# A change to a kernel

A Trainium2 kernel in raw Bass. Each change is traced through the code before it is run; then its result is given, and at the end why.

## The inputs

From the reference program:

~~~python
D_MODEL = 1024
BATCH = 1
SEQ = 256
DEPTH = 1
A_HEADS = 8
A_HEAD_DIM = 64
A_WIDTH = A_HEADS * A_HEAD_DIM
MOBA_BLOCK = 256
MOBA_TOPK = 3
MOBA_Q_CHUNK = 32
REL_BUCKETS = 32
REL_MAX_DIST = 128
B_HEADS = 8
B_HEAD_DIM = 64
B_WIDTH = B_HEADS * B_HEAD_DIM
DECAY_LORA = 64
AAA_LORA = 64
GATE_LORA = 160
GN_EPS = 64e-5
COL_A = 3 * A_WIDTH
COL_B = 3 * B_WIDTH + DECAY_LORA + AAA_LORA + GATE_LORA
COL_G = 2 * D_MODEL
TOTAL_IN = COL_A + COL_B + COL_G
PEER_HEADS = 8
PEER_NKEYS = 128
PEER_EXPERTS = PEER_NKEYS * PEER_NKEYS
PEER_TOPK = 16
PEER_QDIM = 256
PEER_HALF = PEER_QDIM // 2
PEER_CHUNK = 128
RMS_EPS = 1e-6
NEG = -1e30
kernel_name = 'moba_rwkv7_peer_hybrid'
_drawn_inputs = setup_inputs
def setup_inputs(seed: int = 0) -> dict:
    key = jax.random.key(seed)
    ks = jax.random.split(key, 26)
    f32 = jnp.float32
    L = DEPTH
    def nrm(k, shape, scale):
        return jax.random.normal(k, shape, f32) * scale
    ratio = jnp.arange(B_WIDTH, dtype=f32) / (B_WIDTH - 1)
    return {
        'x': nrm(ks[0], (BATCH, SEQ, D_MODEL), 1.0),
        'norm1_g': 1.0 + nrm(ks[1], (L, D_MODEL), 0.02),
        'w_in': nrm(ks[2], (L, D_MODEL, TOTAL_IN), D_MODEL ** -0.5),
        'rwkv_mu': jax.random.uniform(ks[3], (L, COL_B), f32),
        'w0': (-6.5 + 5.0 * ratio ** 0.85)[None, :] + nrm(ks[4], (L, B_WIDTH), 0.1),
        'w_lora_up': nrm(ks[5], (L, DECAY_LORA, B_WIDTH), 0.1),
        'a0': nrm(ks[6], (L, B_WIDTH), 0.1),
        'a_lora_up': nrm(ks[7], (L, AAA_LORA, B_WIDTH), AAA_LORA ** -0.5),
        'g_lora_up': nrm(ks[8], (L, GATE_LORA, B_WIDTH), GATE_LORA ** -0.5),
        'k_k': 0.85 + nrm(ks[9], (L, B_WIDTH), 0.05),
        'k_a': 1.0 + nrm(ks[10], (L, B_WIDTH), 0.05),
        'r_k': nrm(ks[11], (L, B_HEADS, B_HEAD_DIM), 0.1),
        'lnx_g': 1.0 + nrm(ks[12], (L, B_WIDTH), 0.02),
        'lnx_b': nrm(ks[13], (L, B_WIDTH), 0.02),
        'w_proj_a': nrm(ks[14], (L, A_WIDTH, D_MODEL), A_WIDTH ** -0.5),
        'w_proj_b': nrm(ks[15], (L, B_WIDTH, D_MODEL), B_WIDTH ** -0.5),
        'w_out': nrm(ks[16], (L, D_MODEL, D_MODEL), D_MODEL ** -0.5),
        'norm2_g': 1.0 + nrm(ks[17], (L, D_MODEL), 0.02),
        'peer_wq': nrm(ks[18], (L, D_MODEL, PEER_HEADS * PEER_QDIM), D_MODEL ** -0.5),
        'peer_subkeys': nrm(ks[19], (L, PEER_HEADS, 2, PEER_NKEYS, PEER_HALF), PEER_HALF ** -0.5),
        'peer_u': nrm(ks[20], (L, PEER_EXPERTS, D_MODEL), D_MODEL ** -0.5),
        'peer_v': nrm(ks[21], (L, PEER_EXPERTS, D_MODEL), 0.5),
        'rel_bias': nrm(ks[22], (A_HEADS, REL_BUCKETS), 0.5),
        'normf_g': 1.0 + nrm(ks[23], (D_MODEL,), 0.02),
    }
def setup_inputs(seed=0):
    import zlib
    import numpy as np
    out = dict(_drawn_inputs(seed))
    spreads = {}
    factors = {'lnx_g': 2.976, 'lnx_b': 2.873, 'normf_g': 2.902}
    for name, (base, spread) in spreads.items():
        noise = np.random.default_rng([zlib.crc32(name.encode()), seed]).standard_normal(out[name].shape)
        drawn = base * np.exp(spread * noise) if base else spread * noise
        out[name] = jnp.asarray(drawn.astype(out[name].dtype))
    for name, factor in factors.items():
        out[name] = (out[name] * factor).astype(out[name].dtype)
    return out
~~~

## The kernel

This version passes the check below. Parts that the changes do not touch are left out, as marked.

~~~python
import math
from contextlib import ExitStack
import concourse.bass as bass
from concourse import mybir
F32 = mybir.dt.float32
F32R = mybir.dt.float32r
BF16 = mybir.dt.bfloat16
U32 = mybir.dt.uint32
ALU = mybir.AluOpType
ACT = mybir.ActivationFunctionType
AX_X = mybir.AxisListType.X
P = 128
T = 256
NT = T // P
D = 1024
KT = D // P
HEADS = 8
HD = 64
W = HEADS * HD
CT = W // P
LORA = 64
GLORA = 160
NB_R = 16
NB_IN = 28
NB_GATE = 16
NKEYS = 128
TOPK = 16
RMS_EPS = 1e-6
GN_EPS = 64e-5
NEG = -1e30
LOWEST = -3.0e38
RAW = 4
HALF = NKEYS // 2
PICKS_AT = 12
V_N1, V_N2 = 0, 8
V_W0, V_A0, V_KK, V_KA, V_RK, V_LG, V_LB = 16, 20, 24, 28, 32, 36, 40
V_MU = 44
NMIX = 15
NVEC = V_MU + NMIX
C_ID, C_ONE, C_BLK, C_IOTA, C_M4, C_NM1, C_NM1T, C_LV = 0, 128, 256, 384, 512, 1024, 1152, 1280
LEVELS = [2, 4, 8, 16, 32, 64]
NCONST = C_LV + 128 * len(LEVELS)
def block_program(nc, x, w_in, w_proj, w_out, w_q, u_t, v_t, vecs, gain_row, lora_wa, lora_g, rel_bias_t, bucket_onehot,
                  consts, subkeys_t, out):
    with ExitStack() as ctx:
        def sb(name, shape, dt=F32):
            return ctx.enter_context(nc.sbuf_tensor(name, shape, dt))
        def sem(name):
            return ctx.enter_context(nc.semaphore(name))
        arena_at = -(-nc.sbuf_base // 32) * 32
        arena = sb("arena", [P, P * T])
        xT = sb("xT", [P, KT, T])
        xh = sb("xh", [P, KT, T], F32R)
        xl = sb("xl", [P, KT, T], F32R)
# ... lines 55 to 59 left out
        vec = sb("vec", [P, NVEC])
# ... lines 61 to 65 left out
        gt = sb("gt", [P, T])
        small = sb("small", [P, 96])
        rms = small[:, 56:60]
        kk_scale, gn_scale = small[:, 64:80], small[:, 80:96]
        PS = ctx.enter_context(nc.psum_tensor("PS", [P, 8, 512], F32))
        bias_dram = nc.dram_tensor("bias_rows", [HEADS, 512], F32, kind="Internal").ap()
        ident = con[:, C_ID:C_ID + P]
        ones = con[:, C_ONE:C_ONE + P]
# ... lines 74 to 80 left out
        def area(a, n, *shape):
            v = arena[:, a:a + n]
            if len(shape) == 2:
                return v.rearrange("p (a b) -> p a b", b=shape[1])
            if len(shape) == 3:
                return v.rearrange("p (a b c) -> p a b c", b=shape[1], c=shape[2])
            return v
        gates = area(0, 4096, 16, T)
        oh = nc.alloc_sbuf_tensor_at("oh", [P, KT, T], F32R, offset=arena_at + 4 * 4096)
        ol = nc.alloc_sbuf_tensor_at("ol", [P, KT, T], F32R, offset=arena_at + 4 * 6144)
# ... lines 91 to 93 left out
        sq = area(R0 + 10240, 2048, KT, T)
        xn = area(R0 + 15360, 2048, KT, T)
        q0, k0, v0 = NB_R, NB_R + CT, NB_R + 2 * CT
# ... lines 97 to 107 left out
        def slot(n):
            return area(R0 + 1024 * n, 1024, CT, T)
        gB, bonus, bh, kh, vtok = slot(0), slot(1), slot(4), slot(5), area(R0 + 6144, 1024, NT, W)
        KR = area(R0 + 2048, 2048, CT, 2, T)
# ... lines 112 to 115 left out
        E = area(R0 + 12288, CT * 2 * 129, CT, 2, 129)
# ... lines 117 to 120 left out
        X = area(R0 + 16384, 2048, 16, P)
        XT = area(R0 + 18432, 2048, 16, P)
# ... lines 123 to 125 left out
        ST = area(R0 + 24064, 256, CT, HD)
# ... lines 127 to 129 left out
        qT = area(16384, 4096, 16, T)
        subk = area(20480, 2048, 16, P)
        S = area(22528, 4096, 2, 16, P)
# ... lines 133 to 144 left out
        def query_reversed(a):
            return a.rearrange("p (n t) -> p n t", t=P)[:, :, ::-1]
        def bcast4(a):
            return con[:, a:a + P].unsqueeze(1).to_broadcast([P, 4, P])
        landed = [sem(f"unit_landed{j}") for j in range(RAW)]
        hi_made = sem("hi_made")
        lo_dve = sem("lo_made_by_vector")
        lo_pool = sem("lo_made_by_gpsimd")
        unit_done = sem("unit_multiplied")
        act_evac = sem("act_evacuated")
        dve_evac = sem("dve_evacuated")
# ... lines 156 to 161 left out
        sq_made, ss_made, rms_ps, scaled = sem("sq_made"), sem("ss_made"), sem("rms_spread"), sem("scaled")
        xh_made, xl_dve, xl_pool = sem("xh_made"), sem("xl_made_by_vector"), sem("xl_made_by_gpsimd")
        inv_made, root_made = sem("inverse_made"), sem("root_made")
# ... lines 165 to 180 left out
        p1_ps, p1_sb, x_ps, x_sb = sem("p1_ps"), sem("p1_sb"), sem("x_ps"), sem("x_sb")
        g_ps, g_sb, sk_ps, sk_sb, st_ps, st_sb = (sem("g_ps"), sem("g_sb"), sem("sk_ps"), sem("sk_sb"), sem("st_ps"),
                                                  sem("st_sb"))
        o_ps, o_sb, mu_ps, cen_sb, var_ps, ob_made = (sem("o_ps"), sem("o_sb"), sem("mu_ps"), sem("cen_sb"),
                                                      sem("var_ps"), sem("ob_made"))
        y_made, h_made = sem("y_made"), sem("h_made")
        subk_in, score_ps, score_sb = sem("subk_in"), sem("score_ps"), sem("score_sb")
        shift_made, exp_made, picks_made, picks_ps, picks_sb = (sem("shift_made"), sem("exp_made"), sem("picks_made"),
                                                                sem("picks_ps"), sem("picks_sb"))
        hot_made = sem("hot_made")
        hot_ps = sem("gates_made")
        gates_used = sem("gates_used")
        coef_made = sem("coef_made")
# ... lines 194 to 197 left out
        U_PROJ = NB_IN + NB_GATE
        U_OUT = U_PROJ + KT
        U_Q = U_OUT + KT
        U_U = U_Q + 2 * HEADS
        U_V = U_U + NKEYS
        block = ctx.enter_context(nc.Block())
        @block.sync
        def _(sp):
            def load(src, j):
                sp.dma_start(raw[:, j, :], src).then_inc(landed[j], 16)
            sp.dma_start(con[:, 0:C_M4], consts[:, 0:C_M4]).then_inc(const_in, 16)
            for n in range(NT):
                sp.dma_start(xin[:, n, :], x[P * n:P * n + P, :]).then_inc(x_in, 16)
            sp.dma_start(vec[:], vecs).then_inc(const_in, 16)
            for j in range(RAW):
                load(w_in[j], j)
# ... lines 214 to 246 left out
            with sp.Fori(1, 4) as i:
                for j in range(RAW):
                    sp.wait_ge(unit_done, 4 * i + (U_Q + j - 3))
                    load(w_q[4 * i + j], j)
            for j in range(RAW):
                sp.wait_ge(unit_done, U_U + j - 3)
                load(u_t[j], j)
            with sp.Fori(1, 32) as i:
                for j in range(RAW):
                    sp.wait_ge(unit_done, 4 * i + (U_U + j - 3))
                    load(u_t[4 * i + j], j)
            for j in range(RAW):
                sp.wait_ge(unit_done, U_V + j - 3)
                load(v_t[j], j)
            sp.wait_ge(coef_made, HALF + 2)
            sp.dma_start(gain_all, gain_row.to_broadcast([P, D])).then_inc(gain_in, 16)
            with sp.Fori(1, 32) as i:
                for j in range(RAW):
                    sp.wait_ge(unit_done, 4 * i + (U_V + j - 3))
                    load(v_t[4 * i + j], j)
            for n in range(4):
                sp.wait_ge(fin_sb, n + 1)
                sp.dma_start(out.rearrange("(n p) d -> n p d", p=P)[n // 2, :, 512 * (n % 2):512 * (n % 2) + 512],
                             result[:, n // 2, 512 * (n % 2):512 * (n % 2) + 512]).then_inc(stored, 16)
            sp.wait_ge(stored, 64)
        @block.tensor
        def _(pe):
            mm = nc.tensor.matmul
            LO_DVE_SKIP = U_OUT + 4 - NB_R
            def splits_ready(g, lo_sem, lo_count):
                pe.wait_ge(hi_made, g + 1)
                pe.wait_ge(lo_sem, lo_count)
            def product(ps, s, mh, ml, k0=0, k1=KT, tile_ready=None):
                for k in range(k0, k1):
                    if tile_ready:
                        tile_ready(k)
                    c = slice(P * k, P * k + P)
                    mm(ps, hi[:, s, c], mh[:, k, :], start=(k == k0), stop=False)
                    mm(ps, hi[:, s, c], ml[:, k, :], start=False, stop=False)
                    last = mm(ps, lo[:, s, c], mh[:, k, :], start=False, stop=(k == k1 - 1))
                return last
            def spread_rms(n):
                pe.wait_ge(root_made, n + 1)
                for t in range(NT):
                    last = mm(PS[:, 2, P * t:P * t + P], rms[:, t:t + 1].to_broadcast([P, P]), ident, start=True,
                              stop=True)
                last.then_inc(rms_ps, 1)
            def low_part_made(n):
                def wait(k):
                    if k < XL_POOL:
                        pe.wait_ge(xl_pool, XL_POOL * n + k + 1)
                    else:
                        pe.wait_ge(xl_dve, (KT - XL_POOL) * n + k - XL_POOL + 1)
                return wait
            pe.sem_inc(act_evac, 2)
            pe.sem_inc(hot_ps, 2)
            pe.wait_ge(x_in, 32)
            pe.wait_ge(const_in, 32)
            for b in range(4):
                for c in range(4):
                    k, n = 2 * b + c // 2, c % 2
                    last = nc.tensor.transpose(PS[:, 4 + b, P * c:P * c + P], xin[:, n, P * k:P * k + P], ident)
                last.then_inc(xt_ps, 1)
            spread_rms(0)
            def first_unit(i, j, tile_ready=None):
                splits_ready(4 * i + j, lo_dve, 4 * i + (j + 1))
                pe.wait_ge(act_evac, 4 * i + (j + 1))
                product(PS[:, j % 2, 0:T], j, xh, xl, tile_ready=tile_ready).then_inc(unit_done, 1)
            first_unit(0, 0, low_part_made(0))
            pe.wait_ge(lora_in, 80)
# ... lines 317 to 323 left out
            def in_unit(i, j):
                splits_ready(4 * i + j, lo_pool, 4 * i + (j + 1 - NB_R))
                pe.wait_ge(act_evac, 4 * i + (j + 1))
                product(PS[:, j % 2, 0:T], j, xh, xl).then_inc(unit_done, 1)
            def units(*gs):
                for g in gs:
                    in_unit(g // 4, g % 4)
# ... lines 331 to 344 left out
            def head_sums(bank, src):
                for n in range(NT):
                    for c in range(CT):
                        a = 8 * n + 2 * c
                        last = mm(PS[:, bank, a:a + 2], src[:, c, P * n:P * n + P], head_cols, start=True, stop=True)
                return last
            def spread_heads(bank, scale):
                for c in range(CT):
                    for n in range(NT):
                        a = 8 * n + 2 * c
                        b = T * (c % 2) + P * n
                        last = mm(PS[:, bank + c // 2, b:b + P], scale[:, HD * a:HD * a + P], ident, start=True,
                                  stop=True)
                return last
# ... lines 359 to 504 left out
            pe.wait_ge(gn_wide, 1)
            spread_heads(5, osb_flat).then_inc(gn_ps, 1)
            units(43)
            evacs = U_PROJ
            pe.wait_ge(act_evac, 2 + evacs)
            for g in range(U_PROJ, U_OUT):
                splits_ready(g, lo_pool, g + 1 - NB_R)
                if g >= U_PROJ + 2:
                    pe.wait_ge(dve_evac, g - U_PROJ - 1)
                product(PS[:, g % 2, 0:T], g % 4, oh, ol, 0, 4)
                pe.wait_ge(ob_made, 1)
                product(PS[:, g % 2, T:2 * T], g % 4, oh, ol, 4, 8).then_inc(unit_done, 1)
            def sum_squares(k):
                pe.wait_ge(sq_made, k + 1)
                for t in range(NT):
                    last = mm(PS[:, 2 + t, 0:1], sq[:, k, P * t:P * t + P], ones[:, 0:1], start=(k == 0),
                              stop=(k == KT - 1))
                return last
            for g in range(U_OUT, U_Q):
                splits_ready(g, *((lo_pool, g + 1 - NB_R) if g < U_OUT + 4 else (lo_dve, g + 1 - LO_DVE_SKIP)))
                if g >= U_OUT + 2:
                    pe.wait_ge(h_made, g - U_OUT - 1)
                else:
                    pe.wait_ge(dve_evac, g - U_PROJ - 1)
                product(PS[:, g % 2, 0:T], g % 4, xh, xl,
                        tile_ready=(lambda k: pe.wait_ge(y_made, k + 1)) if g == U_OUT else None
                        ).then_inc(unit_done, 1)
                if g >= U_OUT + 2:
                    sum_squares(g - U_OUT - 2)
            sum_squares(KT - 2)
            sum_squares(KT - 1).then_inc(ss_made, 1)
            spread_rms(1)
            def query_unit(i, j, tile_ready=None):
                splits_ready(4 * i + (U_Q + j), lo_dve, 4 * i + (U_Q + j + 1 - LO_DVE_SKIP))
                pe.wait_ge(act_evac, 4 * i + (U_PROJ + j + 1))
                product(PS[:, j % 2, 0:T], j, xh, xl, tile_ready=tile_ready).then_inc(unit_done, 1)
            for j in range(4):
                query_unit(0, j, None if j else low_part_made(1))
            with pe.Fori(1, 4) as i:
                for j in range(4):
                    query_unit(i, j)
            evacs += U_U - U_Q
            pe.wait_ge(act_evac, evacs + 2)
            pe.wait_ge(subk_in, 16)
            for m in range(8):
                n, q = m // 4, m % 4
                if m >= 4:
                    pe.wait_ge(score_sb, m - 3)
                for u in range(4 * q, 4 * q + 4):
                    last = mm(PS[:, 4 + m % 4, P * (u % 4):P * (u % 4) + P], qT[:, u, P * n:P * n + P], subk[:, u, :],
                              start=True, stop=True)
                last.then_inc(score_ps, 1)
            def expert_unit(i, j):
                splits_ready(4 * i + (U_U + j), lo_pool, 4 * i + (U_OUT + 4 - NB_R + j + 1))
                product(PS[:, U_BANKS[j], 0:T], j, xh, xl).then_inc(unit_done, 1)
            def gated_unit(i, j):
                n = 4 * i + (j - HALF)
                expert_unit(i, j)
                pe.wait_ge(hot_made, n + 1)
                pe.wait_ge(gates_used, n + 1)
                for k in range(4):
                    last = mm(PS[:, 2 + j % 2, P * k:P * k + P], oh1[:, j % 2, k, :], oh2[:, j % 2, k, :],
                              start=True, stop=True)
                last.then_inc(hot_ps, 1)
            pe.wait_ge(score_sb, 8)
            for j in range(4):
                expert_unit(0, j)
            with pe.Fori(1, PICKS_AT + 1) as i:
                for j in range(4):
                    pe.wait_ge(act_evac, 4 * i + (evacs + 2 + j - 3))
                    expert_unit(i, j)
            pe.wait_ge(picks_made, 1)
# ... lines 577 to 580 left out
            with pe.Fori(PICKS_AT + 1, HALF // 4) as i:
                for j in range(4):
                    pe.wait_ge(act_evac, 4 * i + (evacs + 2 + j - 3))
                    expert_unit(i, j)
            pe.wait_ge(picks_sb, 3)
            for j in range(4):
                pe.wait_ge(act_evac, evacs + 2 + HALF + j - 3)
                gated_unit(HALF // 4, j)
            with pe.Fori(HALF // 4 + 1, NKEYS // 4) as i:
# ... lines 590 to 592 left out
            evacs += NKEYS
            pe.wait_ge(act_evac, evacs + 2)
            pe.wait_ge(gates_used, HALF + 2)
            pe.wait_ge(zero_made, 1)
# ... lines 597 to 602 left out
            with pe.Fori(0, NKEYS // 4) as i:
                for j in range(4):
# ... lines 605 to 607 left out
                    for b in range(4):
# ... lines 609 to 613 left out
                        last = mm(o, gh[:, j, t], lo[:, j, c], start=False, stop=False, skip_group_check=True)
                    last.then_inc(unit_done, 1)
            for b in range(4):
                mm(PS[:, b, :], zeros[:, 0:P], zeros, start=False, stop=True,
                   skip_group_check=True).then_inc(acc_done, 1)
        @block.scalar
        def _(act):
            def make_hi(G, j):
                act.wait_ge(landed[j], 16 * G + 16)
                nc.scalar.copy(hi[:, j, :], raw[:, j, :]).then_inc(hi_made, 1)
            def next_hi(G, j):
                make_hi(G if j < 2 else G + 1, (j + 2) % 4)
            def rms_root(n):
                act.wait_ge(inv_made, n + 1)
                nc.scalar.activation(rms[:, 0:2], rms[:, 0:2], ACT.Sqrt).then_inc(root_made, 1)
            def operand_high(n):
                for k in range(KT):
                    act.wait_ge(scaled, KT * n + k + 1)
                    nc.scalar.copy(xh[:, k, :], xn[:, k, :]).then_inc(xh_made, 1)
            nc.scalar.preload_act_table(ACT.Sqrt)
            act.wait_ge(x_in, 32)
            for n in range(NT):
                nc.scalar.activation(sq.rearrange("p a b -> p (a b)")[:, D * n:D * n + D], xin[:, n, :], ACT.Square,
                                     accum_out=rms[:, n:n + 1]).then_inc(ss_made, 1)
            make_hi(0, 0)
            rms_root(0)
            operand_high(0)
            make_hi(0, 1)
            def in_evac(i, j):
                next_hi(i, j)
                act.wait_ge(unit_done, 4 * i + (j + 1))
                nc.scalar.copy(pT[:, 4 * i + j, :], PS[:, j % 2, 0:T]).then_inc(act_evac, 1)
            def gate_evac(*gs):
                for g in gs:
                    next_hi(g // 4, g % 4)
                    act.wait_ge(unit_done, g + 1)
                    nc.scalar.activation(gates[:, (g - NB_IN - 4) % NB_GATE, :], PS[:, g % 2, 0:T],
                                         ACT.Sigmoid).then_inc(act_evac, 1)
            in_evac(0, 0)
            act.wait_ge(rows_ps, 1)
            nc.scalar.copy(rowsb[0:HEADS, :], PS[0:HEADS, 3, :]).then_inc(rows_sb, 1)
            for j in range(1, 4):
                in_evac(0, j)
# ... lines 657 to 693 left out
            for n in range(NT):
                act.wait_ge(vA_ps, n + 1)
                nc.scalar.copy(vtokA[:, n, :], PS[:, 4 + n, :]).then_inc(vA_sb, 1)
            gate_evac(28, 29, 30, 31)
            for n, dst in enumerate((vtok[:, 0, :], vtok[:, 1, :], tokk, tokb)):
                act.wait_ge(tok_ps, n + 1)
                nc.scalar.copy(dst, PS[:, (6, 7, 2, 3)[n], :]).then_inc(tok_sb, 1)
            act.wait_ge(sc_max, 2)
            for h in range(HEADS):
# ... lines 703 to 705 left out
            for h in range(HEADS):
                act.wait_ge(pt_ps, h + 1)
                nc.scalar.copy(PT01[:, h, :], PS[:, h % 4, 0:T]).then_inc(pt_sb, 1)
                nc.scalar.copy(PT2[:, h, :], PS[:, h % 4, T:T + P]).then_inc(pt_sb, 1)
            gate_evac(32, 33, 34)
            for n in range(4 * len(LEVELS) - 4):
                act.wait_ge(flip_ps, n + 1)
                q = n % 4
                nc.scalar.copy(XT[:, 4 * q:4 * q + 4, :].rearrange("p a b -> p (a b)"), PS[:, q, :]).then_inc(flip_sb, 1)
            gate_evac(*range(35, 42))
            act.wait_ge(gn_inv, 1)
            nc.scalar.activation(gn_scale, gn_scale, ACT.Sqrt).then_inc(gn_root, 1)
            gate_evac(42, 43)
            for g in range(U_PROJ, U_Q):
                next_hi(g // 4, g % 4)
            nc.scalar.preload_act_table(ACT.Sqrt)
            rms_root(1)
            operand_high(1)
            with act.Fori(0, 4) as i:
                for j in range(4):
                    next_hi(i + U_Q // 4, j)
                    act.wait_ge(unit_done, 4 * i + (U_Q + j + 1))
                    nc.scalar.copy(qT[:, 4 * i + j, :], PS[:, j % 2, 0:T]).then_inc(act_evac, 1)
            for m in range(8):
                act.wait_ge(score_ps, m + 1)
                nc.scalar.copy(S[:, m // 4, 4 * (m % 4):4 * (m % 4) + 4, :].rearrange("p a b -> p (a b)"),
                               PS[:, 4 + m % 4, :]).then_inc(score_sb, 1)
            nc.scalar.preload_act_table(ACT.Gelu)
            with act.Fori(0, PICKS_AT) as i:
                for j in range(4):
                    next_hi(i + U_U // 4, j)
                    act.wait_ge(unit_done, 4 * i + (U_U + j + 1))
                    nc.scalar.activation(coef[:, 4 * i + j, :], PS[:, U_BANKS[j], 0:T], ACT.Gelu).then_inc(act_evac, 1)
            act.wait_ge(shift_made, 2)
            nc.scalar.activation(bvs, bvs, ACT.Exp).then_inc(exp_made, 1)
            nc.scalar.preload_act_table(ACT.Gelu)
            with act.Fori(PICKS_AT, HALF // 4) as i:
                for j in range(4):
                    next_hi(i + U_U // 4, j)
                    act.wait_ge(unit_done, 4 * i + (U_U + j + 1))
                    nc.scalar.activation(coef[:, 4 * i + j, :], PS[:, U_BANKS[j], 0:T], ACT.Gelu).then_inc(act_evac, 1)
            with act.Fori(HALF // 4, NKEYS // 4) as i:
                for j in range(4):
                    next_hi(i + U_U // 4, j)
                    act.wait_ge(unit_done, 4 * i + (U_U + j + 1))
                    h = PS[:, U_BANKS[j], 0:T]
                    nc.scalar.activation(h, h, ACT.Gelu).then_inc(act_evac, 1)
            def make_gh(i, j):
                act.wait_ge(unit_done, 4 * i + (U_V + j - 3))
                nc.scalar.copy(gh[:, j % 4, :], coef[:, 4 * i + j, :]).then_inc(gh_made, 1)
            act.wait_ge(coef_made, HALF + 2)
            make_gh(0, 0)
# ... lines 758 to 776 left out
        def _(pool):
            def make_lo(i, j):
                pool.wait_ge(hi_made, 4 * i + (j + 1))
                nc.gpsimd.tensor_tensor(lo[:, j, :], raw[:, j, :], hi[:, j, :].bitcast(F32),
                                        ALU.subtract).then_inc(lo_pool, 1)
            def operand_low(n):
                for k in range(XL_POOL):
                    pool.wait_ge(xh_made, KT * n + k + 1)
                    nc.gpsimd.tensor_tensor(xl[:, k, :], xn[:, k, :], xh[:, k, :].bitcast(F32),
                                            ALU.subtract).then_inc(xl_pool, 1)
            operand_low(0)
            with pool.Fori(NB_R // 4, NB_IN // 4 + 1) as i:
                for j in range(4):
                    make_lo(i, j)
            pool.wait_ge(mask_in, 16)
            for q in range(2):
                pool.wait_ge(mat_sb, 4 * q + 4)
                nc.gpsimd.tensor_tensor(XT[:, 4 * q:4 * q + 4, :], mats[:, 4 * q:4 * q + 4, 2, :], bcast4(C_NM1T),
                                        ALU.mult).then_inc(xt_masked, 1)
                pool.wait_ge(xt_masked, q + 1)
                nc.gpsimd.tensor_tensor(XT[:, 4 * q:4 * q + 4, :], XT[:, 4 * q:4 * q + 4, :], bcast4(C_ID),
                                        ALU.add).then_inc(xt_made, 1)
            with pool.Fori(NB_IN // 4 + 1, U_OUT // 4 + 1) as i:
                for j in range(4):
                    make_lo(i, j)
            operand_low(1)
            with pool.Fori(0, NKEYS // 4) as i:
                for j in range(4):
                    make_lo(i + U_U // 4, j)
        @block.vector
        def _(dve):
            steps = [0]
            def link(ins):
                steps[0] += 1
                ins.then_inc(dve_step, 1)
                dve.wait_ge(dve_step, steps[0])
            V = nc.vector
            def make_lo(g, j):
                dve.wait_ge(hi_made, g)
                V.tensor_tensor(lo[:, j, :], raw[:, j, :], hi[:, j, :].bitcast(F32),
                                ALU.subtract).then_inc(lo_dve, 1)
            def per_channel(a):
                return vec[:, a:a + 1]
            def rms_inverse(dst, src, inv):
                link(V.tensor_scalar(dst, src, 1.0 / D, RMS_EPS, ALU.mult, ALU.add))
                V.reciprocal(dst, dst).then_inc(inv, 1)
            def rms_scale(n, gain):
                dve.wait_ge(rms_ps, n + 1)
                for k in range(KT):
                    V.scalar_tensor_tensor(out=xn[:, k, :], in0=xT[:, k, :], scalar=per_channel(gain + k),
                                           in1=PS[:, 2, 0:T], op0=ALU.mult, op1=ALU.mult).then_inc(scaled, 1)
                for k in range(XL_POOL, KT):
                    dve.wait_ge(xh_made, KT * n + k + 1)
                    V.tensor_tensor(xl[:, k, :], xn[:, k, :], xh[:, k, :].bitcast(F32), ALU.subtract).then_inc(xl_dve, 1)
            V.memset(relb[0:64, :], NEG).then_inc(dve_step, 1)
            steps[0] += 1
            for b in range(4):
                dve.wait_ge(xt_ps, b + 1)
                V.tensor_copy(xT[:, 2 * b:2 * b + 2, :], PS[:, 4 + b, :].rearrange("p (a b) -> p a b", a=2)
                              ).then_inc(xt_sb, 1)
            dve.wait_ge(ss_made, NT)
            rms_inverse(rms[:, 0:2], rms[:, 0:2], inv_made)
            make_lo(1, 0)
            dve.wait_ge(xt_sb, 4)
            rms_scale(0, V_N1)
            for j in range(1, 4):
                make_lo(j + 1, j)
            with dve.Fori(1, NB_R // 4) as i:
                for j in range(4):
                    make_lo(4 * i + (j + 1), j)
            dve.wait_ge(act_evac, 2 + NB_R)
            m15 = pT[:, 0:NMIX, :]
            V.tensor_tensor(mix[:, :, 1:T], m15[:, :, 0:T - 1], m15[:, :, 1:T], ALU.subtract)
# ... lines 850 to 854 left out
            def split_out(dst0, src):
                link(V.tensor_copy(oh[:, dst0[0]:dst0[1], :], src))
                return V.tensor_tensor(ol[:, dst0[0]:dst0[1], :], src, oh[:, dst0[0]:dst0[1], :].bitcast(F32),
                                       ALU.subtract)
# ... lines 859 to 927 left out
            def bank4(b):
                return PS[:, b, :].rearrange("p (a b) -> p a b", a=4)
# ... lines 930 to 992 left out
            V.tensor_copy(osb_flat.rearrange("p (a b) -> p a b", b=HD),
                          gn_scale.unsqueeze(2).to_broadcast([P, 16, HD])).then_inc(gn_wide, 1)
            dve.wait_ge(gn_ps, 1)
            for b in range(2):
                last = V.tensor_tensor(ocen[:, 2 * b:2 * b + 2, :], ocen[:, 2 * b:2 * b + 2, :],
                                       PS[:, 5 + b, :].rearrange("p (a b) -> p a b", a=2), ALU.mult)
            link(last)
            link(V.tensor_tensor(ocen, ocen, bonus, ALU.add))
            split_out((4, 8), ocen).then_inc(ob_made, 1)
            ya, yb = xn[:, 0, :], xn[:, 1, :]
            dve.wait_ge(act_evac, 2 + U_PROJ)
            for g in range(U_PROJ, U_OUT):
                k = g - U_PROJ
                dve.wait_ge(unit_done, g + 1)
                V.tensor_tensor(ya, PS[:, g % 2, 0:T], gates[:, k, :], ALU.mult)
                last = V.tensor_tensor(yb, PS[:, g % 2, T:2 * T], gates[:, KT + k, :], ALU.mult)
                last.then_inc(dve_evac, 1)
                dve.wait_ge(dve_evac, k + 1)
                link(V.tensor_tensor(ya, ya, yb, ALU.add))
                link(V.tensor_copy(xh[:, k, :], ya))
                V.tensor_tensor(xl[:, k, :], ya, xh[:, k, :].bitcast(F32), ALU.subtract).then_inc(y_made, 1)
                dve.wait_ge(y_made, k + 1)
            for g in range(U_OUT, U_Q):
                if g >= U_OUT + 2:
                    make_lo(g + 3, (g + 2) % 4)
                k = g - U_OUT
                dve.wait_ge(unit_done, g + 1)
                V.tensor_tensor(xT[:, k, :], xT[:, k, :], PS[:, g % 2, 0:T], ALU.add).then_inc(h_made, 1)
                dve.wait_ge(h_made, k + 1)
                V.tensor_tensor(sq[:, k, :], xT[:, k, :], xT[:, k, :], ALU.mult).then_inc(sq_made, 1)
            dve.wait_ge(ss_made, NT + 1)
            rms_inverse(rms[:, 0:2].unsqueeze(2), PS[:, 2:4, 0:1], inv_made)
            rms_scale(1, V_N2)
            for j in (2, 3):
                make_lo(U_Q + j + 1, j)
            with dve.Fori(1, 4) as i:
                for j in range(4):
                    make_lo(4 * i + (U_Q + j + 1), j)
            for n in range(NT):
                dve.wait_ge(score_sb, 8)
                def top16(values, vals, idx):
                    N = len(values)
                    for u in range(N):
                        last = V.max(vals[u][:, 0:8], values[u])
                    link(last)
                    for u in range(N):
                        last = V.max_index(idx[u][:, 0:8], vals[u][:, 0:8], values[u])
                    link(last)
                    for u in range(N):
                        last = V.match_replace(values[u], vals[u][:, 0:8], values[u], LOWEST)
                    link(last)
                    for u in range(N):
                        last = V.max(vals[u][:, 8:16], values[u])
                    link(last)
                    for u in range(N):
                        last = V.max_index(idx[u][:, 8:16], vals[u][:, 8:16], values[u])
                    link(last)
# ... lines 1050 to 1091 left out
            def one_hots(i, j):
                dve.wait_ge(hot_ps, 4 * i + (j + 1))
                for k in range(4):
                    t = 16 * i + (4 * j + k)
                    V.tensor_scalar(oh1[:, j % 2, k, :], iota_ps, i1T[:, bass.ds(t, 1)], gT[:, bass.ds(t, 1)],
                                    ALU.is_equal, ALU.mult)
                V.tensor_tensor(oh2[:, j % 2], iota_ps.unsqueeze(1).to_broadcast([P, 4, P]),
                                i2T[:, bass.ds(16 * i + 4 * j, 4)].unsqueeze(2).to_broadcast([P, 4, P]),
                                ALU.is_equal).then_inc(hot_made, 1)
            def coefficients(i, j):
                n = 4 * i + j
                dve.wait_ge(hot_ps, n + 3)
                dve.wait_ge(coef_made, n + 2)
                c = coef[:, :, bass.ds(4 * n, 4)]
                V.tensor_tensor(c, PS[:, 2 + j % 2, :].rearrange("p (t k) -> p k t", t=4), c,
                                ALU.mult).then_inc(gates_used, 1)
                dve.wait_ge(act_evac, n + (2 + U_PROJ + 16 + HALF + 1))
                dve.wait_ge(gates_used, n + 3)
                c = coef[:, n + HALF, :]
                V.tensor_tensor(c, PS[:, U_BANKS[j], 0:T], c, ALU.mult).then_inc(coef_made, 1)
# ... lines 1112 to 1125 left out
            with dve.Fori(0, NKEYS // 4) as i:
                for j in range(4):
                    dve.wait_ge(gh_made, 4 * i + (j + 1))
                    V.tensor_tensor(gl[:, j, :], coef[:, 4 * i + j, :], gh[:, j, :].bitcast(F32),
                                    ALU.subtract).then_inc(gl_made, 1)
                    make_lo(4 * i + (U_V + j + 1), j)
            dve.wait_ge(gain_in, 16)
# ... lines 1133 to 1140 left out
                h = slice(512 * (b % 2), 512 * (b % 2) + 512)
                V.scalar_tensor_tensor(out=result[:, b // 2, h], in0=PS[:, b, :], scalar=rms[:, b // 2 * 2:b // 2 * 2 + 1],
                                       in1=gain_all[:, h], op0=ALU.mult, op1=ALU.mult).then_inc(fin_sb, 1)
XL_POOL = 5
S_BANKS = [6, 7, 2, 3]
U_BANKS = [0, 1, 4, 5]
REL_ROW = 1
BIAS_OUT, BIAS_IN = 5, 8
def chunk_head(m):
    return m // 8, HD * (m % 8 // 4), m % 4
def shape_constants(np):
    r = np.arange(P)
    c = np.zeros((P, NCONST), np.float32)
# ... lines 1154 to 1160 left out
    def lower_left(n):
        t, s = r[:, None], r[None, :]
        return (t // (2 * n) == s // (2 * n)) & (t // n % 2 == 1) & (s // n % 2 == 0)
# ... lines 1164 to 1179 left out
def kernel(**inputs):
# ... lines 1181 to 1185 left out
    def units(w):
        n = w.shape[1] // P
        return _np.ascontiguousarray(w.reshape(KT, P, n, P).transpose(2, 1, 0, 3)).reshape(n, P, D)
    def cols(a):
        return a.reshape(-1, P).T
# ... lines 1191 to 1222 left out
    for name, a in arrays.items():
        a = _np.ascontiguousarray(a)
        sent[f"in_{name}"] = a
        args.append(nc.dram_tensor(f"in_{name}", a.shape, _mybir.dt.from_np(a.dtype), kind="ExternalInput").ap())
    args.append(nc.dram_tensor("out_0", (T, D), F32, kind="ExternalOutput").ap())
# ... lines 1228 to 1231 left out
~~~

## The check

Each version is built for the chip and then run in the instruction-level simulator with its race detector on. The run must end, and the outputs must be finite and agree with the reference within bounds. A version can fail by a data race, a semaphore race, a deadlock, NaN or inf, wrong values, a read of memory that it has not written, or a refusal by the build. The simulator fills memory that was never written with NaN and refuses most reads of bytes that still belong to an earlier tile. The race detector takes semaphore waits and drains, with what follows from them, as order. Queue order serves between TensorE's matmuls and transposes, except in the row-tile case below; on another engine it does not order a compute instruction's write after an earlier compute instruction's read, whatever the distance. It also counts as data races, when nothing orders them, two engines on one PSUM bank and 32-partition quadrant, reads included; two matmuls from different row tiles of one tiling mode into one bank and quadrant; and two Pool instructions in which different Q7 cores both read or both write the same 16 partitions, the cores being counted from each operand's start partition. A wait on an engine's compute instruction covers its earlier compute instructions. Most reads of SBUF or PSUM bytes last written under another tensor's name are refused, padding included.

## Change 1, to the kernel above

~~~diff
--- before.py
+++ after.py
@@ -184,6 +184,9 @@
         o_ps, o_sb, mu_ps, cen_sb, var_ps, ob_made = (sem("o_ps"), sem("o_sb"), sem("mu_ps"), sem("cen_sb"),
                                                       sem("var_ps"), sem("ob_made"))
         y_made, h_made = sem("y_made"), sem("h_made")
+        ysum_made, yh_made = sem("gated_sum_made"), sem("y_high_made")
+        qh_made, ql_made, h_kept, sums_made = (sem("query_high_made"), sem("query_low_made"), sem("h_kept"),
+                                               sem("square_sums_made"))
         subk_in, score_ps, score_sb = sem("subk_in"), sem("score_ps"), sem("score_sb")
         shift_made, exp_made, picks_made, picks_ps, picks_sb = (sem("shift_made"), sem("exp_made"), sem("picks_made"),
                                                                 sem("picks_ps"), sem("picks_sb"))
@@ -272,7 +275,7 @@
         @block.tensor
         def _(pe):
             mm = nc.tensor.matmul
-            LO_DVE_SKIP = U_OUT + 4 - NB_R
+            LO_DVE_SKIP = U_Q - NB_R
             def splits_ready(g, lo_sem, lo_count):
                 pe.wait_ge(hi_made, g + 1)
                 pe.wait_ge(lo_sem, lo_count)
@@ -285,10 +288,10 @@
                     mm(ps, hi[:, s, c], ml[:, k, :], start=False, stop=False)
                     last = mm(ps, lo[:, s, c], mh[:, k, :], start=False, stop=(k == k1 - 1))
                 return last
-            def spread_rms(n):
+            def spread_rms(n, bank):
                 pe.wait_ge(root_made, n + 1)
                 for t in range(NT):
-                    last = mm(PS[:, 2, P * t:P * t + P], rms[:, t:t + 1].to_broadcast([P, P]), ident, start=True,
+                    last = mm(PS[:, bank, P * t:P * t + P], rms[:, t:t + 1].to_broadcast([P, P]), ident, start=True,
                               stop=True)
                 last.then_inc(rms_ps, 1)
             def low_part_made(n):
@@ -307,7 +310,7 @@
                     k, n = 2 * b + c // 2, c % 2
                     last = nc.tensor.transpose(PS[:, 4 + b, P * c:P * c + P], xin[:, n, P * k:P * k + P], ident)
                 last.then_inc(xt_ps, 1)
-            spread_rms(0)
+            spread_rms(0, 2)
             def first_unit(i, j, tile_ready=None):
                 splits_ready(4 * i + j, lo_dve, 4 * i + (j + 1))
                 pe.wait_ge(act_evac, 4 * i + (j + 1))
@@ -508,39 +511,40 @@
             evacs = U_PROJ
             pe.wait_ge(act_evac, 2 + evacs)
             for g in range(U_PROJ, U_OUT):
+                k = g - U_PROJ
                 splits_ready(g, lo_pool, g + 1 - NB_R)
-                if g >= U_PROJ + 2:
-                    pe.wait_ge(dve_evac, g - U_PROJ - 1)
-                product(PS[:, g % 2, 0:T], g % 4, oh, ol, 0, 4)
-                pe.wait_ge(ob_made, 1)
-                product(PS[:, g % 2, T:2 * T], g % 4, oh, ol, 4, 8).then_inc(unit_done, 1)
-            def sum_squares(k):
-                pe.wait_ge(sq_made, k + 1)
-                for t in range(NT):
-                    last = mm(PS[:, 2 + t, 0:1], sq[:, k, P * t:P * t + P], ones[:, 0:1], start=(k == 0),
-                              stop=(k == KT - 1))
-                return last
+                if k >= 3:
+                    pe.wait_ge(y_made, k - 2)
+                product(PS[:, PROJ_BANKS[k % 3], 0:T], g % 4, oh, ol, 0, 4)
+                if k == 0:
+                    pe.wait_ge(ob_made, 1)
+                product(PS[:, PROJ_BANKS[k % 3], T:2 * T], g % 4, oh, ol, 4, 8).then_inc(unit_done, 1)
             for g in range(U_OUT, U_Q):
-                splits_ready(g, *((lo_pool, g + 1 - NB_R) if g < U_OUT + 4 else (lo_dve, g + 1 - LO_DVE_SKIP)))
-                if g >= U_OUT + 2:
-                    pe.wait_ge(h_made, g - U_OUT - 1)
-                else:
-                    pe.wait_ge(dve_evac, g - U_PROJ - 1)
-                product(PS[:, g % 2, 0:T], g % 4, xh, xl,
-                        tile_ready=(lambda k: pe.wait_ge(y_made, k + 1)) if g == U_OUT else None
-                        ).then_inc(unit_done, 1)
-                if g >= U_OUT + 2:
-                    sum_squares(g - U_OUT - 2)
-            sum_squares(KT - 2)
-            sum_squares(KT - 1).then_inc(ss_made, 1)
-            spread_rms(1)
+                k = g - U_OUT
+                splits_ready(g, lo_pool, g + 1 - NB_R)
+                if k >= 4:
+                    pe.wait_ge(ql_made, k - 3)
+                    pe.wait_ge(sq_made, k - 3)
+                    pe.wait_ge(h_kept, k - 3)
+                product(PS[:, OUT_BANKS[k % 4], 0:T], g % 4, xh, xl,
+                        tile_ready=(lambda k: pe.wait_ge(y_made, k + 1)) if k == 0 else None).then_inc(unit_done, 1)
             def query_unit(i, j, tile_ready=None):
                 splits_ready(4 * i + (U_Q + j), lo_dve, 4 * i + (U_Q + j + 1 - LO_DVE_SKIP))
                 pe.wait_ge(act_evac, 4 * i + (U_PROJ + j + 1))
-                product(PS[:, j % 2, 0:T], j, xh, xl, tile_ready=tile_ready).then_inc(unit_done, 1)
-            for j in range(4):
-                query_unit(0, j, None if j else low_part_made(1))
-            with pe.Fori(1, 4) as i:
+                product(PS[:, j % 2, 0:T], j, oh, ol, tile_ready=tile_ready).then_inc(unit_done, 1)
+            query_unit(0, 0, lambda k: pe.wait_ge(ql_made, k + 1))
+            query_unit(0, 1)
+            query_unit(0, 2)
+            pe.wait_ge(sums_made, 1)
+            for t in range(NT):
+                last = mm(PS[:, 7, t:t + 1], gt[:, P * t:P * t + P], ones[:, 0:1], start=True, stop=True)
+            last.then_inc(ss_made, 1)
+            query_unit(0, 3)
+            query_unit(1, 0)
+            spread_rms(1, 6)
+            for j in range(1, 4):
+                query_unit(1, j)
+            with pe.Fori(2, 4) as i:
                 for j in range(4):
                     query_unit(i, j)
             evacs += U_U - U_Q
@@ -554,9 +558,9 @@
                     last = mm(PS[:, 4 + m % 4, P * (u % 4):P * (u % 4) + P], qT[:, u, P * n:P * n + P], subk[:, u, :],
                               start=True, stop=True)
                 last.then_inc(score_ps, 1)
-            def expert_unit(i, j):
-                splits_ready(4 * i + (U_U + j), lo_pool, 4 * i + (U_OUT + 4 - NB_R + j + 1))
-                product(PS[:, U_BANKS[j], 0:T], j, xh, xl).then_inc(unit_done, 1)
+            def expert_unit(i, j, tile_ready=None):
+                splits_ready(4 * i + (U_U + j), lo_pool, 4 * i + (U_Q - NB_R + j + 1))
+                product(PS[:, U_BANKS[j], 0:T], j, xh, xl, tile_ready=tile_ready).then_inc(unit_done, 1)
             def gated_unit(i, j):
                 n = 4 * i + (j - HALF)
                 expert_unit(i, j)
@@ -567,7 +571,8 @@
                               start=True, stop=True)
                 last.then_inc(hot_ps, 1)
             pe.wait_ge(score_sb, 8)
-            for j in range(4):
+            expert_unit(0, 0, low_part_made(1))
+            for j in range(1, 4):
                 expert_unit(0, j)
             with pe.Fori(1, PICKS_AT + 1) as i:
                 for j in range(4):
@@ -626,8 +631,8 @@
             def rms_root(n):
                 act.wait_ge(inv_made, n + 1)
                 nc.scalar.activation(rms[:, 0:2], rms[:, 0:2], ACT.Sqrt).then_inc(root_made, 1)
-            def operand_high(n):
-                for k in range(KT):
+            def operand_high(n, k0=0, k1=KT):
+                for k in range(k0, k1):
                     act.wait_ge(scaled, KT * n + k + 1)
                     nc.scalar.copy(xh[:, k, :], xn[:, k, :]).then_inc(xh_made, 1)
             nc.scalar.preload_act_table(ACT.Sqrt)
@@ -716,20 +721,40 @@
             act.wait_ge(gn_inv, 1)
             nc.scalar.activation(gn_scale, gn_scale, ACT.Sqrt).then_inc(gn_root, 1)
             gate_evac(42, 43)
-            for g in range(U_PROJ, U_Q):
+            for g in range(U_PROJ, U_OUT):
+                k = g - U_PROJ
                 next_hi(g // 4, g % 4)
+                act.wait_ge(ysum_made, k + 1)
+                nc.scalar.copy(xh[:, k, :], PS[:, PROJ_BANKS[k % 3], 0:T]).then_inc(yh_made, 1)
+            for g in range(U_OUT, U_Q):
+                k = g - U_OUT
+                next_hi(g // 4, g % 4)
+                h = PS[:, OUT_BANKS[k % 4], 0:T]
+                act.wait_ge(h_made, k + 1)
+                nc.scalar.activation(oh[:, k, :], h, ACT.Copy, scale=vec[:, V_N2 + k:V_N2 + k + 1]).then_inc(qh_made, 1)
+                nc.scalar.copy(xT[:, k, :], h).then_inc(h_kept, 1)
+            def query_evac(i, j):
+                next_hi(i + U_Q // 4, j)
+                act.wait_ge(unit_done, 4 * i + (U_Q + j + 1))
+                nc.scalar.copy(qT[:, 4 * i + j, :], PS[:, j % 2, 0:T]).then_inc(act_evac, 1)
             nc.scalar.preload_act_table(ACT.Sqrt)
+            for j in range(4):
+                query_evac(0, j)
             rms_root(1)
-            operand_high(1)
-            with act.Fori(0, 4) as i:
-                for j in range(4):
-                    next_hi(i + U_Q // 4, j)
-                    act.wait_ge(unit_done, 4 * i + (U_Q + j + 1))
-                    nc.scalar.copy(qT[:, 4 * i + j, :], PS[:, j % 2, 0:T]).then_inc(act_evac, 1)
+            for j in range(4):
+                query_evac(1, j)
+                if j:
+                    operand_high(1, 2 * j - 2, 2 * j)
+            operand_high(1, 6, 8)
+            with act.Fori(2, 4) as i:
+                for j in range(4):
+                    query_evac(i, j)
+            act.wait_ge(xl_pool, 2 * XL_POOL)
+            act.wait_ge(xl_dve, 2 * (KT - XL_POOL))
             for m in range(8):
                 act.wait_ge(score_ps, m + 1)
-                nc.scalar.copy(S[:, m // 4, 4 * (m % 4):4 * (m % 4) + 4, :].rearrange("p a b -> p (a b)"),
-                               PS[:, 4 + m % 4, :]).then_inc(score_sb, 1)
+                nc.scalar.activation(S[:, m // 4, 4 * (m % 4):4 * (m % 4) + 4, :].rearrange("p a b -> p (a b)"),
+                                     PS[:, 4 + m % 4, :], ACT.Copy, scale=rms[:, m // 4:m // 4 + 1]).then_inc(score_sb, 1)
             nc.scalar.preload_act_table(ACT.Gelu)
             with act.Fori(0, PICKS_AT) as i:
                 for j in range(4):
@@ -796,7 +821,7 @@
                 pool.wait_ge(xt_masked, q + 1)
                 nc.gpsimd.tensor_tensor(XT[:, 4 * q:4 * q + 4, :], XT[:, 4 * q:4 * q + 4, :], bcast4(C_ID),
                                         ALU.add).then_inc(xt_made, 1)
-            with pool.Fori(NB_IN // 4 + 1, U_OUT // 4 + 1) as i:
+            with pool.Fori(NB_IN // 4 + 1, U_Q // 4) as i:
                 for j in range(4):
                     make_lo(i, j)
             operand_low(1)
@@ -820,11 +845,12 @@
             def rms_inverse(dst, src, inv):
                 link(V.tensor_scalar(dst, src, 1.0 / D, RMS_EPS, ALU.mult, ALU.add))
                 V.reciprocal(dst, dst).then_inc(inv, 1)
-            def rms_scale(n, gain):
+            def rms_scale(n, gain, bank, k0=0, k1=KT):
                 dve.wait_ge(rms_ps, n + 1)
-                for k in range(KT):
+                for k in range(k0, k1):
                     V.scalar_tensor_tensor(out=xn[:, k, :], in0=xT[:, k, :], scalar=per_channel(gain + k),
-                                           in1=PS[:, 2, 0:T], op0=ALU.mult, op1=ALU.mult).then_inc(scaled, 1)
+                                           in1=PS[:, bank, 0:T], op0=ALU.mult, op1=ALU.mult).then_inc(scaled, 1)
+            def operand_low(n):
                 for k in range(XL_POOL, KT):
                     dve.wait_ge(xh_made, KT * n + k + 1)
                     V.tensor_tensor(xl[:, k, :], xn[:, k, :], xh[:, k, :].bitcast(F32), ALU.subtract).then_inc(xl_dve, 1)
@@ -838,7 +864,8 @@
             rms_inverse(rms[:, 0:2], rms[:, 0:2], inv_made)
             make_lo(1, 0)
             dve.wait_ge(xt_sb, 4)
-            rms_scale(0, V_N1)
+            rms_scale(0, V_N1, 2)
+            operand_low(0)
             for j in range(1, 4):
                 make_lo(j + 1, j)
             with dve.Fori(1, NB_R // 4) as i:
@@ -999,35 +1026,57 @@
             link(last)
             link(V.tensor_tensor(ocen, ocen, bonus, ALU.add))
             split_out((4, 8), ocen).then_inc(ob_made, 1)
-            ya, yb = xn[:, 0, :], xn[:, 1, :]
+            def y_low(k):
+                dve.wait_ge(yh_made, k + 1)
+                V.tensor_tensor(xl[:, k, :], PS[:, PROJ_BANKS[k % 3], 0:T], xh[:, k, :].bitcast(F32),
+                                ALU.subtract).then_inc(y_made, 1)
             dve.wait_ge(act_evac, 2 + U_PROJ)
-            for g in range(U_PROJ, U_OUT):
-                k = g - U_PROJ
-                dve.wait_ge(unit_done, g + 1)
-                V.tensor_tensor(ya, PS[:, g % 2, 0:T], gates[:, k, :], ALU.mult)
-                last = V.tensor_tensor(yb, PS[:, g % 2, T:2 * T], gates[:, KT + k, :], ALU.mult)
-                last.then_inc(dve_evac, 1)
-                dve.wait_ge(dve_evac, k + 1)
-                link(V.tensor_tensor(ya, ya, yb, ALU.add))
-                link(V.tensor_copy(xh[:, k, :], ya))
-                V.tensor_tensor(xl[:, k, :], ya, xh[:, k, :].bitcast(F32), ALU.subtract).then_inc(y_made, 1)
-                dve.wait_ge(y_made, k + 1)
-            for g in range(U_OUT, U_Q):
-                if g >= U_OUT + 2:
-                    make_lo(g + 3, (g + 2) % 4)
-                k = g - U_OUT
-                dve.wait_ge(unit_done, g + 1)
-                V.tensor_tensor(xT[:, k, :], xT[:, k, :], PS[:, g % 2, 0:T], ALU.add).then_inc(h_made, 1)
-                dve.wait_ge(h_made, k + 1)
-                V.tensor_tensor(sq[:, k, :], xT[:, k, :], xT[:, k, :], ALU.mult).then_inc(sq_made, 1)
+            for k in range(KT):
+                pa, pb = PS[:, PROJ_BANKS[k % 3], 0:T], PS[:, PROJ_BANKS[k % 3], T:2 * T]
+                dve.wait_ge(unit_done, U_PROJ + k + 1)
+                yb = xn[:, k % 2, :]
+                V.tensor_tensor(pa, pa, gates[:, k, :], ALU.mult)
+                link(V.tensor_tensor(yb, pb, gates[:, KT + k, :], ALU.mult))
+                V.tensor_tensor(pa, pa, yb, ALU.add).then_inc(ysum_made, 1)
+                if k:
+                    y_low(k - 1)
+            y_low(KT - 1)
+            def query_low(k):
+                dve.wait_ge(qh_made, k + 1)
+                dve.wait_ge(h_kept, k + 1)
+                V.scalar_tensor_tensor(out=ol[:, k, :], in0=PS[:, OUT_BANKS[k % 4], 0:T], scalar=per_channel(V_N2 + k),
+                                       in1=oh[:, k, :].bitcast(F32), op0=ALU.mult, op1=ALU.subtract).then_inc(ql_made, 1)
+            def square(k):
+                h = PS[:, OUT_BANKS[k % 4], 0:T]
+                dve.wait_ge(h_kept, k + 1)
+                V.tensor_tensor(sq[:, k, :], h, xT[:, k, :], ALU.mult).then_inc(sq_made, 1)
+            for k in range(KT):
+                h = PS[:, OUT_BANKS[k % 4], 0:T]
+                dve.wait_ge(unit_done, U_OUT + k + 1)
+                V.tensor_tensor(h, xT[:, k, :], h, ALU.add).then_inc(h_made, 1)
+                if k:
+                    square(k - 1)
+                    query_low(k - 1)
+                if k == 6:
+                    make_lo(U_Q + 1, 0)
+            query_low(KT - 1)
+            square(KT - 1)
+            make_lo(U_Q + 2, 1)
+            dve.wait_ge(sq_made, KT)
+            V.tensor_reduce(gt[:], sq.rearrange("p k t -> p t k"), AX_X, ALU.add).then_inc(sums_made, 1)
+            make_lo(U_Q + 3, 2)
+            make_lo(U_Q + 4, 3)
             dve.wait_ge(ss_made, NT + 1)
-            rms_inverse(rms[:, 0:2].unsqueeze(2), PS[:, 2:4, 0:1], inv_made)
-            rms_scale(1, V_N2)
-            for j in (2, 3):
-                make_lo(U_Q + j + 1, j)
-            with dve.Fori(1, 4) as i:
+            rms_inverse(rms[:, 0:2], PS[:, 7, 0:2], inv_made)
+            for j in range(4):
+                make_lo(U_Q + 4 + j + 1, j)
+                if j:
+                    rms_scale(1, V_N2, 6, 2 * j - 2, 2 * j)
+            rms_scale(1, V_N2, 6, 6, 8)
+            with dve.Fori(2, 4) as i:
                 for j in range(4):
                     make_lo(4 * i + (U_Q + j + 1), j)
+            operand_low(1)
             for n in range(NT):
                 dve.wait_ge(score_sb, 8)
                 def top16(values, vals, idx):
@@ -1144,6 +1193,8 @@
 XL_POOL = 5
 S_BANKS = [6, 7, 2, 3]
 U_BANKS = [0, 1, 4, 5]
+PROJ_BANKS = [0, 1, 7]
+OUT_BANKS = [2, 3, 4, 5]
 REL_ROW = 1
 BIAS_OUT, BIAS_IN = 5, 8
 def chunk_head(m):
~~~

### Trace

1. Hunks in order.
 - Six new semaphores: `ysum_made, yh_made, qh_made, ql_made, h_kept, sums_made`.
 - TensorE: `LO_DVE_SKIP` becomes `U_Q - NB_R`. `spread_rms` takes a bank. Projection units rotate through banks 0, 1, 7 and output units through 2, 3, 4, 5. Query units read `oh, ol`. The square sums go to bank 7 from `gt`, and the second spread goes to bank 6. `expert_unit(0, 0)` gains `low_part_made(1)`.
 - ScalarE: writes `xh` from PSUM, writes `oh` and `xT` from PSUM, interleaves query evacuation with `operand_high`, and scales scores by `rms`.
 - Pool: low parts now run up to unit 59.
 - VectorE: gating and residual sums in place in PSUM, `ol`, `sq`, a reduction into `gt`, and a new order of low parts.

2. Counts. `U_PROJ`=44, `U_OUT`=52, `U_Q`=60, `U_U`=76. Pool's `Fori(NB_IN // 4 + 1, U_Q // 4)` is 8..14, so units 32..59, and Pool has made 44 low parts in all. Unit 59 waits for lo_pool 44, and the first expert waits for 4*0+44+0+1=45. VectorE made 16, and unit 60 waits for 60+1-44=17. The counts agree. `act_evac` still totals 46 before the queries, so units 60, 61 and 62 wait for 45, 46 and 47.

3. Projection banks. Trip k=0: `pa` is gated in bank 0, then `yb` is made under `link`, whose wait covers both, and the sum follows with `ysum_made` 1. ScalarE reads bank 0 only after that, while VectorE moves to bank 1 for k=1. `y_low(0)` waits for `yh_made` 1. Can TensorE re-enter bank 0 early? Unit k=3 waits for `y_made` 1, which follows both readers. For k=7 (bank 1), `y_made` 5 covers k=4. All three banks stay apart.

4. Is bank 7 free at k=2? Its earlier users are partly unseen. TensorE has passed `act_evac` 46 and, at k=0, `ob_made` 1. These cover all earlier ScalarE and VectorE work, and the single wait suffices because the count never falls. The same waits cover banks 2 to 6.

5. Write after read on `yb = xn[:, k % 2, :]`: trip 2 rewrites buffer 0, read by the sum of trip 0. Queue order alone gives nothing here. However, trip 1 ran `y_low(0)`, which waited for `yh_made` 1, and ScalarE raised that after `ysum_made` 1. So trip 0's sum had completed.

6. Output banks. k=0: VectorE writes `h = xT + h` in bank 2, ScalarE makes `oh` and then copies `h` to `xT`, and `h_kept` 1 ends its use. `square(0)` and `query_low(0)` run after VectorE's own bank 3 add and wait for `h_kept` 1. ScalarE is then at most on bank 3 while VectorE reads bank 2. Unit k=4 waits for ql, sq and kept 1, and unit k=7 for 4. `xT` is overwritten only after `h_made`, which its reader raised. `oh` and `ol` are rewritten after unit 52, and TensorE queue order puts every projection read before that.

7. Operand legality. Each VectorE instruction has one PSUM tensor input, and its PSUM writes are 4-byte, as the Trainium skill's PSUM page requires. ScalarE's `scale=` is a [128,1] SBUF operand, which the ScalarE page allows, and Copy is in every table set. Whether the builder takes Copy with a tensor scale is not shown. `gt` and `ones` are both F32. The positional order of `tensor_reduce` arguments is not confirmed by any printed line.

8. Deadlock through the high and low parts. `make_lo(U_Q + 1, 0)` at k=6 needs hi 61, made by ScalarE's `next_hi` for g=58, ahead of its wait for `h_made` 7. Its load needs unit 56, already done. Unit 62's hi comes at the start of `query_evac(0, 0)`. Unit 63's comes at `query_evac(0, 1)`, which needs unit 60 evacuated, and unit 60 needs ql 8 and lo 17. Both precede VectorE's wait.

9. Square sums. VectorE waits for `sq_made` 8, reduces into `gt`, and raises `sums_made`. TensorE waits after unit 62, whose lo 19 VectorE makes next. `ss_made` then reaches 3. `rms_inverse` reads bank 7, ScalarE takes the root after `query_evac(0, 3)`, and TensorE spreads after unit 64. Unit 64 needs lo 21, made right after `rms_inverse`. No cycle is found there.

10. The second query row. VectorE's j=1 makes the low part of unit 65 (hi 66 from `query_evac(0, 3)`) before waiting for `rms_ps` 2. ScalarE's j=1 waits for unit 65 and then scaled 9 and 10, produced after that low part. At j=3 unit 67 needs hi 68, from `query_evac(1, 1)`, before ScalarE's next scaled wait. The final `operand_high(1, 6, 8)` needs scaled 16, which VectorE emits without a further hi wait. Fori trips 2 and 3 only need hi from units two earlier.

11. `xh` is overwritten by the second `operand_high` after ScalarE saw unit 60 done, past all output units. Pool's and VectorE's `xl` writes wait for `xh_made`, so they inherit that. The first expert unit waits for each `xl` tile, which implies `xh`.

12. Overlays. R0's line is left out. `ol` ends at 8192, and with `ST` ending at R0+24320 inside 32768, R0=8192 is plausible. Then `sq` lies on qT units 8..15 and `xn` on `S`. Is qT unit 8 written too early? ScalarE first waited for `inv_made` 2, which follows the `sq` reduction. Before `S`, `act.wait_ge(xl_pool, 2 * XL_POOL)` asks 10=5+5 and `xl_dve` asks 6=3+3. These cover all `xn` readers, ScalarE's own included through `xh_made` 16. `coef` over `oh` waits for expert units, after all queries.

13. Score banks 4..7: bank 6 was read by `rms_scale`. TensorE waits for `act_evac` 62, and ScalarE's later evacuations follow scaled 16. Bank 7's read is before `inv_made` 2.

14. Values. Queries use h·gain without the root, and each score row n is multiplied by `rms[:, n]`, the per-token partition factor. This is equal by linearity. `rms` is ScalarE's own write, ordered through root_made, rms_ps and scaled. `xT` keeps h, and the expert path still uses the normalised `xn`.

15. Left-out lines might wait on the now never-raised `dve_evac`. Every printed wait on it is removed, and nothing printed remains.

16. Weighing: no printed line yields a race, cycle or wrong value. The riskiest new access is `S` over `xn`, closed by the `xl_pool` and `xl_dve` waits. Remaining doubt lies with the builder's view of the scaled Copy and with unseen lines. The forecast is that the version should pass.

Verdict before the run: it passes the check (chance of passing: 83 in 100).

### Result

The version passed the check. It also gave the right result on a Trainium2 chip.

## Why change 1 passed

A near version failed with a data race:

~~~text
PsumBankConflict: PSUM bank conflict (core 0): DVE READ(PS) and the earlier Activation READ(PS) both use PSUM bank 5, partitions 0-31, and nothing orders them: the earlier instruction is Activation instruction #234 and engine DVE is only synchronized with Activation instructions through #233.
Prior Instruction I-4185 : ACT TensorCopy out=[dt.float32@xT_set+1792:[[2048, 128], [1, 256]]] in=[dt.float32@PS_set+2560:[[4096, 128], [1, 256]]]  update:S[h_kept]++1
[cut]
~~~

From that version to this one:

~~~diff
--- before.py
+++ after.py
@@ -750,4 +750,6 @@
                 for j in range(4):
                     query_evac(i, j)
+            act.wait_ge(xl_pool, 2 * XL_POOL)
+            act.wait_ge(xl_dve, 2 * (KT - XL_POOL))
             for m in range(8):
                 act.wait_ge(score_ps, m + 1)
@@ -1042,4 +1044,5 @@
             def query_low(k):
                 dve.wait_ge(qh_made, k + 1)
+                dve.wait_ge(h_kept, k + 1)
                 V.scalar_tensor_tensor(out=ol[:, k, :], in0=PS[:, OUT_BANKS[k % 4], 0:T], scalar=per_channel(V_N2 + k),
                                        in1=oh[:, k, :].bitcast(F32), op0=ALU.mult, op1=ALU.subtract).then_inc(ql_made, 1)
~~~

The tightest place is the last output tile, k = 7. ScalarE reads its bank twice: the scaled copy that raises `qh_made`, then `nc.scalar.copy(xT[:, k, :], h).then_inc(h_kept, 1)`. `query_low` reads the same bank on VectorE. Inside the loop `square(k - 1)` runs first and has already waited for `h_kept`. After the loop the order flips: `query_low(KT - 1)` precedes `square(KT - 1)`, so only its own `dve.wait_ge(h_kept, k + 1)` holds it back.

The near version lacked that line. Its message fits: xT offset 1792 = 7·256 and PS offset 2560 = 5·512, so the prior read is the k = 7 copy from bank 5 (`OUT_BANKS[3]`). VectorE was synchronized through #233, likely the `qh_made` activation, and the unordered one was #234. The VectorE reader is not printed, but is likely `query_low(7)`.

The rule is that two engines on one bank and 32-partition quadrant conflict when nothing orders them, reads included. The message shows it, and the Trainium skill's PSUM page says the same of the chip.

The near diff also adds the `xl_pool` and `xl_dve` waits. If `S` overlies `xn`, as step 12 infers, they keep `S` from being written while `xn` is still read for the low parts. Their absence alone was not run.

The trace in hindsight. The forecast was right. Step 6 decided it: it has `query_low` "wait for h_kept 1", though it ran k = 0 and never the flipped order at k = 7, the one trip where that wait is not redundant. Step 12 closes `S` over `xn` with 10 and 6, which recount correctly. Step 16 ranked that access riskiest, while the printed failure was in bank 5.

Steps 12 (`R0`, `coef` over `oh`) and 15 (`dve_evac`) rested on left-out lines; step 4 on partly unseen earlier bank users. The pass settles step 7's two doubts, the scaled Copy and the `tensor_reduce` arguments, and step 15's: no left-out wait hung.

To carry over. When a change lets two engines read one PSUM bank, check each reader's own wait against the other engine's last read, including the trip after the loop where the call order differs.
